# A change to a kernel

A Trainium2 kernel in raw Bass. Each change is traced through the code before it is run; then its result is given, and at the end why.

## The inputs

From the reference program:

~~~python
D_MODEL = 1024
BATCH = 1
SEQ = 256
DEPTH = 1
GLA_HEADS = 4
GLA_DK = 128
GLA_DV = 256
GLA_RANK = 16
GLA_TAU = 16.0
GLA_CHUNK = 64
MOBA_HEADS = 8
MOBA_DH = 64
MOBA_BLOCK = 256
MOBA_TOPK = 3
MOBA_Q_CHUNK = 16
REL_BUCKETS = 32
REL_MAX_DIST = 128
D_FF = 2816
CONV_W = 3
EPS = 1e-6
N_BRANCHES = 2
NEG_INF = -1e30
GLA_QK_W = GLA_HEADS * GLA_DK
GLA_V_W = GLA_HEADS * GLA_DV
MOBA_W = MOBA_HEADS * MOBA_DH
IN_SPLITS = (GLA_QK_W, GLA_QK_W, GLA_V_W, GLA_V_W, GLA_RANK, MOBA_W, MOBA_W, MOBA_W, N_BRANCHES * D_MODEL)
D_IN = 2 * GLA_QK_W + 2 * GLA_V_W + GLA_RANK + 3 * MOBA_W + N_BRANCHES * D_MODEL
D_MIX = D_MODEL
SB_HEADS = 8
SB_HEAD_DIM = 64
SB_WIDTH = SB_HEADS * SB_HEAD_DIM
POOL_WINDOWS = (2, 4, 8, 16)
POOL_GROUPS = len(POOL_WINDOWS)
POOL_WIDTH = D_MIX - SB_WIDTH
POOL_GROUP_DIM = POOL_WIDTH // POOL_GROUPS
IN_PROJ_COLS = 3 * SB_WIDTH + POOL_WIDTH
Q_BLOCK = 128
N_MEM = 256
MEM_HEADS = 4
MEM_HEAD_DIM = D_MODEL // MEM_HEADS
N_EXPERTS = 32
TOP_K = 4
def setup_inputs(seed=0):
    out = dict(first_inputs(seed))
    for name, value in second_inputs(seed + 1).items():
        if name != "x":
            out[name + "_2"] = value
    for name, value in third_inputs(seed + 2).items():
        if name != "x":
            out[name + "_3"] = value
    return out
def setup_inputs(seed=0):
    import zlib
    import numpy as np
    out = dict(_drawn_inputs(seed))
    spreads = {}
    factors = {'g_mem_q_2': 3.033,
     'b_expert_in_2': 5.637,
     'b_expert_out_2': 5.234,
     'l0_ffn1_norm_3': 3.948,
     'l0_a_q_norm_3': 8.0,
     'l0_a_k_norm_3': 8.0,
     'l0_idx_k_norm_3': 4.017,
     'l0_b_q_norm_3': 6.838,
     'l0_b_k_norm_3': 7.09,
     'l0_b_lq1_3': 3.402,
     'l0_b_lk1_3': 4.471,
     'l0_b_subln_3': 5.632,
     'l0_mem_norm_3': 8.0,
     'l0_mem_src_norm_3': 8.0,
     'l0_mem_q_norm_3': 8.0,
     'l0_mem_k_norm_3': 8.0,
     'l0_ffn2_norm_3': 7.668,
     'l1_ffn1_norm_3': 8.0,
     'l1_mix_norm_3': 8.0,
     'l1_c_q_norm_3': 8.0,
     'l1_c_k_norm_3': 8.0,
     'l1_c_rel_bias_3': 2.872,
     'l1_mem_norm_3': 8.0,
     'l1_mem_src_norm_3': 8.0,
     'l1_mem_q_norm_3': 8.0,
     'l1_mem_k_norm_3': 8.0,
     'l1_ffn2_norm_3': 28.255}
    for name, (base, spread) in spreads.items():
        noise = np.random.default_rng([zlib.crc32(name.encode()), seed]).standard_normal(out[name].shape)
        drawn = base * np.exp(spread * noise) if base else spread * noise
        out[name] = jnp.asarray(drawn.astype(out[name].dtype))
    for name, factor in factors.items():
        out[name] = (out[name] * factor).astype(out[name].dtype)
    return out
~~~

## The kernel

This version passes the check below. Parts that the changes do not touch are left out, as marked.

~~~python
import math
from contextlib import ExitStack
import numpy as np
import concourse.bass as bass
from concourse import mybir
F32 = mybir.dt.float32
ALU = mybir.AluOpType
ACT = mybir.ActivationFunctionType
AX_X = mybir.AxisListType.X
P = 128
T = 256
D = 1024
KT = D // P
CH = 4096
SLOTS = 5
# ... lines 16 to 19 left out
LOT = 64
# ... lines 21 to 26 left out
    at, out = 0, {}
# ... lines 28 to 167 left out
        self.filled, self.emptied = filled, emptied
        self.fills, self.of = [0] * 8, {}
    def begin(self, pe, key, bank):
        n = self.fills[bank]
        if n:
            pe.wait_ge(self.emptied[bank], n)
        self.fills[bank] += 1
        self.of[key] = (bank, n)
        return bank
    def skip(self, bank, times):
        self.fills[bank] += times
    def wait_filled(self, eng, key):
        bank, n = self.of[key]
        eng.wait_ge(self.filled[bank], n + 1)
        return bank
    def wait_emptied(self, eng, key):
        bank, n = self.of[key]
        eng.wait_ge(self.emptied[bank], n + 1)
def build(nc, stream, small_d, const_d, onehot_d, x_d, mem2_d, mem3_d, b_down_d, tables_d, out_d):
    n_chunks = stream.shape[0]
    with ExitStack() as ctx:
        def sb(name, cols, parts=P):
            return ctx.enter_context(nc.sbuf_tensor(f"sb_{name}", [parts, cols], F32))
        W = [sb(f"weights{s}", CH) for s in range(SLOTS)]
        X, H, SQ = sb("x", KT * T), sb("h", KT * T), sb("squares", KT * T)
        Q, K, O, R = sb("q", KT * T), sb("k", KT * T), sb("o", KT * T), sb("r", KT * T)
        V = sb("v", 3072)
        A = sb("a", 8192)
        EX, TR = sb("ex", 1024), sb("tr", 1024)
        RSTD, RSTD_X, BOTH_GAINS = sb("rstd", T + 2), sb("rstd_x", T), sb("both_gains", 18)
        ST, SM, REV = sb("stats", 64), sb("softmax_stats", 32), sb("reversal", P)
        NUMS = ctx.enter_context(nc.sbuf_tensor("sb_numbers", [P, 1 + MORE_LOTS], mybir.dt.int32))
        small, const = sb("small", N_SMALL), sb("const", N_CONST)
        PS = [ctx.enter_context(nc.psum_tensor(f"ps{b}", [P, 512], F32)) for b in range(8)]
        sems = {}
        def sem(name):
            if name not in sems:
                sems[name] = ctx.enter_context(nc.semaphore(name))
            return sems[name]
        banks = Banks([sem(f"bank{b}_filled") for b in range(8)], [sem(f"bank{b}_emptied") for b in range(8)])
        loaded = [sem(f"slot{s}_loaded") for s in range(SLOTS + 1)]
# ... lines 209 to 215 left out
        def tile(buf, i, n=1):
            return buf[:, i * T:(i + n) * T]
        def tiles(buf, n, first=0):
# ... lines 219 to 221 left out
        FACTOR, TOKEN_FACTOR = RSTD[:, 0:T], [RSTD[:, T + t:T + t + 1] for t in range(2)]
# ... lines 223 to 227 left out
        MOE_FIRST = 35 + 14
        MOE_CHUNKS = 6
        def full(name, src, gain, dst, eps=eps6):
# ... lines 231 to 239 left out
        def norm_done(eng, name):
            norm_part(eng, name, norm_parts(name) - 1)
# ... lines 242 to 254 left out
        norm(dict(name="n_gla", src=O, n=8, group=2, mat=ones, inv=1 / 256, eps=eps6, gain=gain_of("gla_out"), dst=O))
# ... lines 256 to 260 left out
        norm(dict(name="n_sb", src=O, n=4, group=4, mat=ones, inv=1 / 512, eps=eps5, gain=gain_of("g_sb"), dst=O))
        norm(dict(name="n_pool", src=O[:, 4 * T:], n=4, group=4, mat=ones, inv=1 / 512, eps=eps5,
                  gain=gain_of("g_pool"), dst=O[:, 4 * T:]))
# ... lines 264 to 281 left out
        norm(dict(name="l0_nik", src=R[:, 4 * T:], n=1, group=1, mat=block64, inv=1 / 64, eps=eps6,
                  gain=lambda i: S("idx_k"), dst=R[:, 4 * T:]))
        norm(dict(name="l0_nsub", src=O[:, 4 * T:], n=4, group=1, mat=ones, inv=1 / 128, eps=eps6,
                  gain=gain_of("b_subln", False), dst=O[:, 4 * T:]))
        def half(buf, first, h, lo=0, n=T):
# ... lines 287 to 320 left out
        GLA = dict(EP=A[:, 4096:5120], EN=A[:, 5120:6144], KE=A[:, 6144:7168], KTOK=A[:, 7168:8192],
# ... lines 322 to 344 left out
        PAIR = 2 * LOT
# ... lines 346 to 351 left out
        PAIR_CHUNKS = [(s, c) for c in range(MOE_CHUNKS) for s in range(2)]
# ... lines 353 to 359 left out
        class Lots:
# ... lines 361 to 363 left out
            def sem(self, name):
                return sem(f"{self.tag}_{name}")
            def fill(self, i, bank, k):
                return i * PAIR_FILLS[bank] + (self.base[bank] + k)
            def wait_filled(self, eng, i, fill):
                eng.wait_ge(self.filled[fill[0]], self.fill(i, *fill) + 1)
            def wait_emptied(self, eng, i, fill):
                eng.wait_ge(self.emptied[fill[0]], self.fill(i, *fill) + 1)
        first_lots = Lots("expert", banks.filled, banks.emptied, [0] * 4, loaded, [0] * (SLOTS + 1), released)
        more_lots = Lots("more", [sem(f"more_bank{b}_filled") for b in range(4)],
                         [sem(f"more_bank{b}_emptied") for b in range(4)], [1] * 4,
                         [sem(f"more_slot{i}_loaded") for i in range(SLOTS + 1)], [0] * (SLOTS + 1), sem("more_chunks_released"))
        MORE, MORE_OFF, MORE_POS = O[0:E, 416:448], O[:, 448:464], O[:, 464:468]
# ... lines 377 to 385 stand in the diff
        DOWNS = ["w_down", "l0_ffn1_down", "l0_ffn2_down", "l1_ffn1_down", "l1_ffn2_down"]
        DOWN_BANK = {1: 4, 5: 5, 2: 6, 6: 7, 4: 3, 3: 1, 7: 2}
        ACT_SUMS = [R[:, i * 1024:(i + 1) * 1024] for i in range(2)]
        PARTIAL = [V[:, 2048:2560], V[:, 2560:3072]]
        block = ctx.enter_context(nc.Block())
        @block.tensor
        def _(pe):
            chunk = [0]
            pending = [0]
# ... lines 395 to 401 stand in the diff
                    pending[0] = 0
                    ins.then_inc(released, 1)
                    return None
                return ins
            def next_chunk():
                c = chunk[0]
                chunk[0] += 1
                moe_end = MOE_FIRST + MOE_CHUNKS * E
                if c < MOE_FIRST:
                    slot, nth = c % SLOTS, c // SLOTS
                else:
                    slot = (c - moe_end) % SLOTS
                    nth = (c - moe_end) // SLOTS + loads_before_tail[slot]
                pe.wait_ge(loaded[slot], 16 * (nth + 1))
                last_load[0] = (slot, nth)
                return W[slot]
            def end_chunk():
                pending[0] = 1
# ... lines 420 to 423 left out
            def fm(name, src, chunks, pairs=False, norm=None, between={}):
# ... lines 425 to 491 left out
            def tm(name, src, chunks, cols=512, at=0, between={}):
                for c in range(chunks):
                    w = next_chunk()
                    for t in range(2):
                        b = ring_bank((name, 2 * c + t))
                        for k in range(KT):
                            ins = mm(PS[b][:, 0:cols], src[k][:, t * P:(t + 1) * P],
                                     w[:, k * 512 + at:k * 512 + at + cols], k == 0, k == KT - 1)
                        ins.then_inc(banks.filled[b], 1)
                        if t:
                            end_chunk()
                        if 2 * c + t in between:
                            between[2 * c + t]()
# ... lines 505 to 533 left out
            def late_sums(name):
                b = ring_bank((name, 0))
                pe.wait_ge(sem("squares_summed"), LATE[name] + 1)
                if name == "n_mix":
                    pe.wait_ge(sem("const_loaded"), 16)
                if name != "n_moe":
                    mm(PS[b][:, 0:T], ones, tile(SQ, 0), True, False, True)
                for t in range(2):
                    ins = mm(PS[b][:, T + t:T + t + 1], SQ[:, t * P:(t + 1) * P], ones[:, 0:1],
                             name == "n_moe" and t == 0, True, True)
                ins.then_inc(banks.filled[b], 1)
# ... lines 545 to 561 left out
            def sums(name):
                n = NORMS[name]
                begin_norm(name)
                groups = n["n"] // n["group"]
                for u in range(-(-groups // 2)):
                    b = ring_bank((name, u))
                    for g in range(2 * u, min(2 * u + 2, groups)):
                        for k in range(n["group"]):
                            i = g * n["group"] + k
                            if i % 2 == 0:
                                pe.wait_ge(sem("norm_squares"), squares_number[name] + i // 2 + 1)
                            ins = mm(PS[b][:, (g % 2) * T:(g % 2 + 1) * T], n["mat"],
                                     tile(SQ, g * n["group"] + k), k == 0, k == n["group"] - 1)
                    ins.then_inc(banks.filled[b], 1)
# ... lines 576 to 659 left out
            def seven_products(name, c):
# ... lines 661 to 664 left out
                n_combined = combined_number[name, c] = len(combined_number)
                t1, t2, t4 = COMBINED[c % 2]
                s1, s2, s3, s4 = TOKEN_SUMS
                common, second, fifth, fourth = [banks.begin(pe, (name, part, c), 4 * (c % 2) + i)
                                                 for i, part in enumerate(("common", "second", "fifth", "fourth"))]
                def raw(k_half, n_half):
                    return lambda k, m: w[:, (4 * k_half + k) * 512 + n_half * T + m * P:(4 * k_half + k) * 512 + n_half * T + m * P + P]
                def combined(t):
                    return lambda k, m: t[:, k * T + m * P:k * T + m * P + P]
                def tokens(t_half, k_half):
                    return lambda k: H[:, (4 * k_half + k) * T + t_half * P:(4 * k_half + k) * T + t_half * P + P]
                def summed(s):
                    return lambda k: s[:, k * P:(k + 1) * P]
                def product(b, weights, moving, begins=False, ends=False):
                    for m in range(2):
                        for k in range(4):
                            ins = mm(PS[b][:, m * P:(m + 1) * P], weights(k, m), moving(k), begins and m == k == 0,
                                     ends and k == 3, True)
# ... lines 683 to 689 stand in the diff
                pe.wait_ge(sem("kept"), 3 * g + 1)
                product(common, combined(t2), summed(s2)).then_inc(sem("products"), 1)
                product(fourth, combined(t4), tokens(1, 1), begins=True, ends=True).then_inc(banks.filled[fourth], 1)
                pe.wait_ge(sem("kept"), 3 * g + 2)
                product(fifth, raw(1, 1), summed(s4), ends=True).then_inc(banks.filled[fifth], 1)
                pe.wait_ge(sem("kept"), 3 * g + 3)
                product(common, raw(0, 1), summed(s3), ends=True).then_inc(banks.filled[common], 1)
                end_chunk()
            def down_seven(name, ready):
                for c, tiles_ in enumerate(DOWN_TILES):
                    w = next_chunk()
                    seven_at[name, c] = last_load[0]
                    n_combined = combined_number[name, c] = len(combined_number)
                    half_n, first, last = len(tiles_) // 2, c == 0, c == len(DOWN_TILES) - 1
                    pe.wait_ge(sem(ready), tiles_[-1] + 1)
                    t1, t2, t4 = COMBINED[(c + 1) % 2]
                    s1, s2, s3, s4 = [ACT_SUMS[c % 2][:, i * T:(i + 1) * T] for i in range(4)]
                    def raw(k_half, n_half):
                        at = lambda k, m: (k_half * half_n + k) * D + n_half * 512 + m * P
                        return lambda k, m: w[:, at(k, m):at(k, m) + P]
                    def combined(t):
                        return lambda k, m: t[:, k * 512 + m * P:k * 512 + m * P + P]
                    def tokens(t_half, k_half):
                        at = lambda k: (tiles_[0] + k_half * half_n + k) * T + t_half * P
                        return lambda k: A[:, at(k):at(k) + P]
                    def summed(s):
                        return lambda k: s[:, k * P:(k + 1) * P]
# ... lines 717 to 723 left out
                            pe.wait_ge(sem("combined"), 4 * n_combined + 4)
# ... lines 725 to 1041 left out
                def begin(fill):
                    pe.wait_ge(L.emptied[fill[0]], L.fill(i, *fill))
                    return PS[fill[0]]
                def weights():
                    n = used[0]
                    used[0] += 1
                    slot = moe_order[n % MOE_CHUNKS]
                    pe.wait_ge(L.loaded[slot], (i * 2 + (n // MOE_CHUNKS + L.loaded_base[slot] + 1)) * 16)
                    return moe_slots[slot]
# ... lines 1051 to 1150 left out
            spread(last=True)
            ring[0] = 0
# ... lines 1153 to 1161 stand in the diff
                    for k in range(KT):
                        ins = mm(PS[b][:, 0:T], w[:, k * 512:k * 512 + P], h[k], k == 0, k == KT - 1)
# ... lines 1164 to 1173 left out
                    for u in range(2):
                        banks.wait_emptied(pe, ("iq", u))
                    for t in range(2):
                        for hp in range(0, 4, 2):
                            bs = [banks.begin(pe, ("idx", t, hp + m), 4 + hp + m) for m in range(2)]
                            for j in range(2):
                                for m, b in enumerate(bs):
                                    hh = index_head(hp + m, j)
                                    r0 = 64 * (hh % 2)
                                    ins = mm(PS[b][:, j * T:j * T + (t + 1) * P], half(R, 0, hh, t * P, P),
                                             R[r0:r0 + 64, 4 * T:4 * T + (t + 1) * P], True, True)
                                    if j:
# ... lines 1186 to 1193 stand in the diff
                            bs = [ring_bank(("diff", "logits", i, m)) for m in range(2)]
                            for b in bs:
                                for t in range(2):
                                    mm(PS[b][:, keys(True, t)], REV[:, :], A[:, (8 + i) * 512:(9 + i) * 512][:, keys(True, t)],
# ... lines 1198 to 1213 left out
                        if i >= 2:
                            hh = i - 2
                            values("diff", dict(causal=True, dh=128, v=lambda h_, s: V[:, s * 1024 + 512 + P * h_:s * 1024 + 640 + P * h_]),
                                   hh, tr(hh), lambda: banks.wait_emptied(pe, ("diff", "turned", hh)))
                    sums("l0_nsub")
                    pe.wait_ge(sem("dsa_mask"), 2)
                    softmax_pairs("dsa")
# ... lines 1221 to 1228 stand in the diff
                down(f"{l}_w_out", tiles(O, 8), {1: lambda: pe.wait_ge(sem("subln_scaled"), 1)} if l == "l0" else {},
                     between={1: lambda: sums(f"{l}_nmk")})
# ... lines 1231 to 1233 left out
        def _(act):
            steps = [0]
            def link(ins):
                steps[0] += 1
                ins.then_inc(sem("act_steps"), 1)
                act.wait_ge(sem("act_steps"), steps[0])
            def copy_scaled(key, dst, factor):
                b = banks.wait_filled(act, key)
                act.activation(dst, PS[b][:, :], ACT.Identity, scale=factor).then_inc(banks.emptied[b], 1)
            def copy(key, dst, src=lambda b: PS[b][:, :], func=ACT.Copy, scale=1.0):
                b = banks.wait_filled(act, key)
                act.activation(dst, src(b), func, scale=scale).then_inc(banks.emptied[b], 1)
# ... lines 1246 to 1248 left out
            def copies_v(name, chunks, width, at=0, rounds=None, late=False):
                for c, t in rounds or [(c, t) for c in range(chunks) for t in range(2)]:
                    dst = V[:, t * width + at + c * 512:t * width + at + (c + 1) * 512]
                    if late:
                        copy_scaled((name, 2 * c + t), dst, TOKEN_FACTOR[t])
                    else:
                        copy((name, 2 * c + t), dst)
# ... lines 1256 to 1259 left out
            def squares_only(name, ready):
                n = NORMS[name]
                if last_norm[0]:
                    squares_free(act, last_norm[0])
                last_norm[0] = name
                for part in range(norm_parts(name)):
                    ready(act, part)
                    cols = slice(2 * part * T, min(2 * part + 2, n["n"]) * T)
                    if "first" in n:
                        for i in (2 * part, 2 * part + 1):
                            act.activation(tile(SQ, i), tile(n["src"], i), ACT.Square, scale=n["first"]["gain"](i))
# ... lines 1271 to 1284 stand in the diff
                cols = slice(T if name == "n_moe" else 0, T if name == "n_memkv2" else T + 2)
                act.activation(n.get("factors", RSTD)[:, cols], PS[b][:, cols], ACT.Sqrt, bias=n["eps"],
                               scale=n["inv"]).then_inc(banks.emptied[b], 1)
            def first_root(name):
                n = NORMS[name]
                b = banks.wait_filled(act, (n["first"]["name"], 0))
                act.activation(RSTD_X[:, :], PS[b][:, 0:T], ACT.Sqrt, bias=n["first"]["eps"],
                               scale=n["inv"]).then_inc(banks.emptied[b], 1)
            def token_factors(name):
                act.wait_ge(sem("factors"), LATE[name] + 1)
            def exps(slot, b, causal, factor=None):
                for t in range(2):
                    cols = keys(causal, t)
                    ins = act.activation(ex(slot)[:, cols], PS[b][:, cols], ACT.Exp, bias=stat("nmax", slot)[:, t:t + 1],
                                         scale=factor[:, t:t + 1] if factor is not None else 1.0,
# ... lines 1300 to 1344 left out
            def x_ready(name):
                return lambda eng, part: x_part_added(eng, name, part)
            def swiglu(l, nth, before):
# ... lines 1348 to 1354 left out
                def keep(i, b):
                    act.activation(KEPT[i], PS[b][:, 0:T], ACT.Copy).then_inc(sem("kept"), 1)
# ... lines 1357 to 1362 left out
                for c in range(1, BY_SEVEN):
# ... lines 1364 to 1368 left out
                    act.wait_ge(sem("products"), 3 * g + 1)
# ... lines 1370 to 1372 left out
                    act.wait_ge(sem("products"), 3 * g + 2)
                    if c > 1:
                        banks.wait_emptied(act, (name, "common", c - 1))
# ... lines 1376 to 1378 left out
                    act.wait_ge(sem("products"), 3 * g + 3)
                    if c > 1:
                        banks.wait_emptied(act, (name, "fifth", c - 1))
# ... lines 1382 to 1389 left out
            def memory(l, qn, before):
                name = "mem2" if l == "b2" else f"{l}_mem"
                squares_only(qn, before)
                late_root(qn)
                if l != "b2":
                    squares_only(f"{l}_nmq", x_ready(f"{name}_q"))
                    b = banks.wait_filled(act, (f"{l}_nmq", 0))
# ... lines 1397 to 1402 stand in the diff
                    act.activation(tile(H, i), tile(H, i), ACT.Identity, scale=S(f"{l}_mem_src_norm", i, i + 1)
                                   ).then_inc(sem(f"{l}_mem_scaled"), 1)
            def memory_values(l, t):
                copy_scaled((f"{l}_mem_v", t), V[:, 2048 + t * 512:2048 + (t + 1) * 512], TOKEN_FACTOR_M[t])
            squares_only("n_mix", lambda eng, part: eng.wait_ge(sem("x_loaded"), 16))
            act.wait_ge(sem("const_loaded"), 16)
            late_root("n_mix")
            for t in range(2):
                b = banks.wait_filled(act, ("z", t))
                t1 = GLA["T1"][:, t * 512:(t + 1) * 512]
                link(act.activation(t1, PS[b][:, :], ACT.Abs))
                link(act.activation(t1, t1, ACT.Exp, scale=-1.0))
                act.activation(t1, t1, ACT.Ln, bias=1.0).then_inc(sem("gla_softplus"), 1)
# ... lines 1416 to 1422 left out
            for u in range(2):
                b = banks.wait_filled(act, ("cum", u))
                act.activation(GLA["EP"][:, u * 512:(u + 1) * 512], PS[b][:, :], ACT.Exp, scale=1 / 16).then_inc(sem("gla_exp"), 1)
# ... lines 1426 to 1538 left out
            def before(eng, part):
                banks.wait_filled(eng, ("moe", 3))
                banks.wait_emptied(eng, ("moe", part))
            for l in ("l0", "l1"):
# ... lines 1543 to 1554 stand in the diff
                    squares_only("l0_nik", lambda eng, part: banks.wait_emptied(eng, "ik"))
                    roots("l0_nik")
                    for u in range(2):
                        banks.wait_emptied(act, ("iq", u))
# ... lines 1559 to 1567 left out
                    for i in range(4 + 2):
                        for m in range(2 if i < 4 else 0):
                            act.wait_ge(sem("diff_max"), 2 * i + m + 1)
                            b, _ = banks.of[("diff", "logits", i, m)]
# ... lines 1572 to 1592 left out
        def _(dve):
            steps = [0]
            def link(ins):
                steps[0] += 1
                ins.then_inc(sem("dve_steps"), 1)
                dve.wait_ge(sem("dve_steps"), steps[0])
# ... lines 1599 to 1603 left out
            def norm_out(name):
                n = NORMS[name]
                groups = n["n"] // n["group"]
# ... lines 1607 to 1613 stand in the diff
                                                       op0=ALU.mult, op1=ALU.mult)
                        if i % 2 or i == n["n"] - 1:
                            ins.then_inc(sem("norm_results"), 1)
            def add_part(name, i, scale=1.0):
                b = banks.wait_filled(dve, (name, i))
                dve.scalar_tensor_tensor(out=tile(X, 2 * i, 2), in0=PS[b][:, :], scalar=scale, in1=tile(X, 2 * i, 2),
# ... lines 1620 to 1623 left out
            def late_norm(name, x_part, meanwhile=lambda: None):
# ... lines 1625 to 1690 left out
            def scale_units(name, dst, units, scale=None):
                for u in units:
                    scale_pair((name, u), tile(dst, 2 * u, 2), scale)
# ... lines 1694 to 1734 left out
            def maxima(b, slot, causal):
# ... lines 1736 to 1744 stand in the diff
                    token_steps[0] += 1
                    dve.tensor_tensor(dst, a, b, op).then_inc(done, 1)
                    dve.wait_ge(done, token_steps[0])
            def combine(name, c):
                slot, nth = seven_at[name, c]
                dve.wait_ge(loaded[slot], 16 * (nth + 1))
                part = lambda k, n: W[slot][:, :].rearrange("p (k n) -> p k n", n=512)[:, 4 * k:4 * k + 4, n * T:(n + 1) * T]
                t1, t2, t4 = [t.rearrange("p (k n) -> p k n", n=T) for t in COMBINED[c % 2]]
                combine_parts(part, t1, t2, t4, combined_number[name, c])
            def combine_parts(part, t1, t2, t4, g):
                done = sem("combined")
                dve.tensor_tensor(t1, part(0, 1), part(0, 0), ALU.subtract).then_inc(done, 1)
                dve.tensor_tensor(part(0, 1), part(1, 1), part(0, 1), ALU.subtract).then_inc(done, 1)
                dve.wait_ge(done, 4 * g + 1)
# ... lines 1759 to 1764 stand in the diff
                slot, nth = seven_at[name, c]
                dve.wait_ge(loaded[slot], 16 * (nth + 1))
                weights = W[slot][:, 0:len(tiles_) * D].rearrange("p (k n) -> p k n", n=D)
                t1, t2, t4 = [t[:, 0:half_n * 512].rearrange("p (k n) -> p k n", n=512) for t in COMBINED[(c + 1) % 2]]
                combine_parts(lambda k, n: weights[:, k * half_n:(k + 1) * half_n, n * 512:(n + 1) * 512], t1, t2, t4,
                              combined_number[name, c])
                dve.wait_ge(sem(acts), tiles_[-1] + 1)
                tokens = A[:, tiles_[0] * T:(tiles_[-1] + 1) * T].rearrange("p (k t) -> p k t", t=T)
                part = lambda t, k: tokens[:, k * half_n:(k + 1) * half_n, t * P:(t + 1) * P]
                s1, s2, s3, s4 = [ACT_SUMS[c % 2][:, i * T:i * T + half_n * P].rearrange("p (k t) -> p k t", t=P) for i in range(4)]
                done = sem("acts_summed")
                for dst, a, b, op in ((s1, part(1, 0), part(1, 1), ALU.add), (s2, s1, part(0, 0), ALU.subtract),
                                      (s3, part(0, 0), part(1, 0), ALU.subtract), (s4, part(0, 1), s2, ALU.subtract)):
                    act_steps[0] += 1
                    dve.tensor_tensor(dst, a, b, op).then_inc(done, 1)
                    dve.wait_ge(done, act_steps[0])
# ... lines 1781 to 1818 left out
                def prepare():
                    norm_done(dve, f"{l}_n{nth}")
                    sum_tokens()
                    combine(name, 1)
# ... lines 1823 to 1844 left out
                    dve.wait_ge(sem("kept"), 3 * g + 1)
                    add((name, "second", c), KEPT[0], gates, 0).then_inc(banks.emptied[b], 1)
                    b = banks.wait_filled(dve, (name, "fifth", c))
                    dve.wait_ge(sem("kept"), 3 * g + 3)
# ... lines 1849 to 2180 left out
            first_lots_pair(LAST_PAIR)
# ... lines 2182 to 2193 stand in the diff
                bt = A[:, 0:heads * 512].rearrange("p (h q k) -> p h q k", h=heads, q=2)
                dve.memset(bt[64:128, :, 0, 64:P], NEG).then_inc(sem(f"bias{nb}_masked"), 1)
                dve.memset(bt[64:128, :, 1, 192:T], NEG).then_inc(sem(f"bias{nb}_masked"), 1)
                if l == "l0":
                    dve.tensor_tensor(LAM[:, 0:64], S("lam", 0, 64), S("lam", 64, 128), ALU.mult)
                    link(dve.tensor_tensor(LAM[:, 64:128], S("lam", 128, 192), S("lam", 192, 256), ALU.mult))
                    dve.tensor_reduce(ST[:, 22:24], LAM.rearrange("p (a b) -> p a b", a=2), AX_X, ALU.add).then_inc(sem("lam_sums"), 1)
                    dve.wait_ge(sem("lam_exp"), 1)
# ... lines 2202 to 2207 stand in the diff
                    for t in range(2):
                        ins = dve.tensor_scalar(IDX_W[:, t * 8:t * 8 + 8], PS[b][:, t * 8:t * 8 + 8], TOKEN_FACTOR[t],
                                                8 ** -0.5 * 0.125, ALU.mult, ALU.mult)
                    ins.then_inc(banks.emptied[b], 1)
                    scale_units("iq", R, [0])
# ... lines 2213 to 2354 left out
        def _(pool):
# ... lines 2356 to 2363 left out
            def load_bias(i, n, ready):
                ready()
                dst = A[:, 0:n * 512].rearrange("p (h q k) -> p h q k", h=n, q=2)
                for t in range(2):
                    src = bass.AP(tensor=tables_d.tensor, offset=i * 16 * TAB + P - P * t, ap=[[1, P], [TAB, n], [1, T]])
                    pool.dma_start(dst[:, :, t, :], src).then_inc(sem(f"bias{i}_loaded"), 16)
# ... lines 2370 to 2376 left out
            pool.dma_start(O[:, :], mem3_d).then_inc(sem("n_mem3_loaded"), 16)
            pool.wait_ge(sem("spread_cleared"), 1)
            pool.dma_start(Y_TOK[0:E, :], b_down_d).then_inc(sem("b_down_loaded"), 16)
            for l in ("l0", "l1"):
# ... lines 2381 to 2389 stand in the diff
def arrays_of(inputs):
    const, onehot = constants()
# ... lines 2392 to 2410 left out
~~~

## The check

Each version is built for the chip and then run in the instruction-level simulator with its race detector on. The run must end, and the outputs must be finite and agree with the reference within bounds. A version can fail by a data race, a semaphore race, a deadlock, NaN or inf, wrong values, a read of memory that it has not written, or a refusal by the build. The simulator fills memory that was never written with NaN and refuses most reads of bytes that still belong to an earlier tile.

## Change 1, to the kernel above

~~~diff
--- before.py
+++ after.py
@@ -377,9 +377,15 @@
         MORE_OH, MORE_W, MORE_E = O[0:E, 768:816], O[0:E, 816:832], O[0:E, 832:848]
         def index_head(pair, j):
             return 4 * (pair // 2) + pair % 2 + 2 * j
-        SCORE, LEFT, LAM = A[:, 6144:6656], A[:, 6656:7168], A[:, 7168:7296]
+        SCORE, LEFT, LAM = A[:, 6144:6656], A[:, 6656:7168], R[:, 5 * T:5 * T + 128]
         COMBINED = [(Q[:, 0:1024], Q[:, 1024:2048], K[:, 0:1024]), (K[:, 1024:2048], O[:, 0:1024], O[:, 1024:2048])]
         TOKEN_SUMS, KEPT = [V[:, i * 512:(i + 1) * 512] for i in range(4)], [V[:, (8 + i) * T:(9 + i) * T] for i in range(4)]
+        PROJECTED = [("q", 1), ("k", 0), ("k", 1), ("v", 0), ("v", 1)]
+        FOUR_SPARE = [O[:, 0:1024], O[:, 1024:2048], V[:, 2048:3072], EX[:, :]]
+        SUMS_AT = {"l0": A[:, 6144:8192], "l1": R[:, 0:2048]}
+        PROJECT_KEPT = [TR[:, i * T:(i + 1) * T] for i in range(4)]
+        def project_buffers(i):
+            return [FOUR_SPARE[(3 * i + j) % 4] for j in range(3)]
         BY_SEVEN = FT // 2
         seven_at, seven_number, combined_number = {}, {}, {}
         DOWN_TILES = [range(4 * c, 4 * c + 4) for c in range(4)] + [range(16, 18), range(18, 22)]
@@ -395,7 +401,7 @@
             ring = [0]
             norm_count, squares_count = [0], [0]
             half_used = [None]
-            last_load, sevens = [None], [0]
+            last_load, sevens, token_sets = [None], [0], [0]
             def mm(out, lhsT, rhs, start, stop, skip=False):
                 ins = pe.matmul(out, lhsT, rhs, start=start, stop=stop, skip_group_check=skip)
                 if pending[0]:
@@ -683,7 +689,55 @@
                     return ins
                 product(common, raw(0, 0), tokens(0, 0), begins=True).then_inc(sem("products"), 1)
                 if c == 1:
-                    pe.wait_ge(sem("tokens_summed"), 4 * (g // (BY_SEVEN - 1) + 1))
+                    token_sets[0] += 1
+                    pe.wait_ge(sem("tokens_summed"), 4 * token_sets[0])
+                pe.wait_ge(sem("combined"), 4 * n_combined + 4)
+                product(fifth, combined(t1), summed(s1), begins=True).then_inc(sem("products"), 1)
+                product(second, raw(1, 0), tokens(0, 1), begins=True, ends=True).then_inc(banks.filled[second], 1)
+                pe.wait_ge(sem("kept"), 3 * g + 1)
+                product(common, combined(t2), summed(s2)).then_inc(sem("products"), 1)
+                product(fourth, combined(t4), tokens(1, 1), begins=True, ends=True).then_inc(banks.filled[fourth], 1)
+                pe.wait_ge(sem("kept"), 3 * g + 2)
+                product(fifth, raw(1, 1), summed(s4), ends=True).then_inc(banks.filled[fifth], 1)
+                pe.wait_ge(sem("kept"), 3 * g + 3)
+                product(common, raw(0, 1), summed(s3), ends=True).then_inc(banks.filled[common], 1)
+                end_chunk()
+            def project_seven(l, i):
+                part, c = PROJECTED[i]
+                name, by_token = f"{l}_{part}", part == "v"
+                g = sevens[0]
+                sevens[0] += 1
+                w = next_chunk()
+                seven_at[name, c], seven_number[name, c] = last_load[0], g
+                n_combined = combined_number[name, c] = len(combined_number)
+                t1, t2, t4 = project_buffers(i)
+                s1, s2, s3, s4 = [SUMS_AT[l][:, j * 512:(j + 1) * 512] for j in range(4)]
+                common, fifth, second, fourth = [banks.begin(pe, (name, role, c), 4 + j if i % 2 == 0 else 7 - j)
+                                                 for j, role in enumerate(("common", "fifth", "second", "fourth"))]
+                def raw(k_half, n_half):
+                    at = lambda k: (4 * k_half + k) * 512 + n_half * T
+                    return lambda k: w[:, at(k):at(k) + T]
+                def combined(t):
+                    return lambda k: t[:, k * T:(k + 1) * T]
+                def tokens(t_half, k_half):
+                    at = lambda k: (4 * k_half + k) * T + t_half * P
+                    return lambda k: H[:, at(k):at(k) + P]
+                def summed(s):
+                    return lambda k: s[:, k * P:(k + 1) * P]
+                def product(b, weights, moving, begins=False, ends=False):
+                    if by_token:
+                        for k in range(4):
+                            ins = mm(PS[b][:, 0:T], moving(k), weights(k), begins and k == 0, ends and k == 3, True)
+                        return ins
+                    for m in range(2):
+                        for k in range(4):
+                            ins = mm(PS[b][:, m * P:(m + 1) * P], weights(k)[:, m * P:(m + 1) * P], moving(k),
+                                     begins and m == k == 0, ends and k == 3, True)
+                    return ins
+                product(common, raw(0, 0), tokens(0, 0), begins=True).then_inc(sem("products"), 1)
+                if i == 0:
+                    token_sets[0] += 1
+                    pe.wait_ge(sem("tokens_summed"), 4 * token_sets[0])
                 pe.wait_ge(sem("combined"), 4 * n_combined + 4)
                 product(fifth, combined(t1), summed(s1), begins=True).then_inc(sem("products"), 1)
                 product(second, raw(1, 0), tokens(0, 1), begins=True, ends=True).then_inc(banks.filled[second], 1)
@@ -1153,9 +1207,14 @@
             for l in ("l0", "l1"):
                 swiglu(l, 1)
                 begin_norm(f"{l}_nmix")
-                fm(f"{l}_q", h, 2, norm=f"{l}_nmix", between={0: lambda: late_sums(f"{l}_nmix")})
-                fm(f"{l}_k", h, 2, between={0: lambda: sums(f"{l}_nq")})
-                tm(f"{l}_v", h, 2, between={0: lambda: sums(f"{l}_nk")})
+                fm(f"{l}_q", h, 1, norm=f"{l}_nmix", between={0: lambda: late_sums(f"{l}_nmix")})
+                project_seven(l, 0)
+                project_seven(l, 1)
+                sums(f"{l}_nq")
+                project_seven(l, 2)
+                project_seven(l, 3)
+                sums(f"{l}_nk")
+                project_seven(l, 4)
                 if l == "l0":
                     w = next_chunk()
                     b = ring_bank("ik")
@@ -1186,8 +1245,8 @@
                                         ins.then_inc(banks.filled[b], 1)
                     norm_done(pe, "l0_nq")
                     norm_done(pe, "l0_nk")
-                    for u in range(4):
-                        banks.wait_emptied(pe, ("l0_v", u))
+                    for c in range(2):
+                        banks.wait_emptied(pe, ("l0_v", "common", c))
                     pe.wait_ge(sem("bias1_masked"), 2)
                     for i in range(4 + 2):
                         if i < 4:
@@ -1221,8 +1280,8 @@
                     banks.wait_emptied(pe, ("dsa", "out", 3))
                 else:
                     norm_done(pe, "l1_nk")
-                    for u in range(4):
-                        banks.wait_emptied(pe, ("l1_v", u))
+                    for c in range(2):
+                        banks.wait_emptied(pe, ("l1_v", "common", c))
                     pe.wait_ge(sem("bias2_masked"), 2)
                     softmax_pairs("band", lambda p: layer_memory_half(l, p - 2) if 2 <= p <= 9 else None)
                     banks.wait_emptied(pe, ("band", "out", 7))
@@ -1271,14 +1330,19 @@
                         act.activation(R[:, cols], n["src"][:, cols], ACT.Square).then_inc(sem("norm_squares"), 1)
                     else:
                         act.activation(SQ[:, cols], n["src"][:, cols], ACT.Square).then_inc(sem("norm_squares"), 1)
-            def roots(name):
+            def logs_and_exps():
+                act.add_instruction(mybir.InstLoadActFuncSet(act_func_set_id=6, name=nc.get_next_instruction_name(),
+                                                             engine=mybir.EngineType.Activation, ins=[], outs=[]))
+            def roots(name, units=None):
                 n = NORMS[name]
                 groups = n["n"] // n["group"]
-                for u in range(-(-groups // 2)):
+                logs_and_exps()
+                for u in range(-(-groups // 2)) if units is None else units:
                     g = min(2, groups - 2 * u)
                     b = banks.wait_filled(act, (name, u))
-                    act.activation(tile(SQ, 2 * u, g), PS[b][:, 0:g * T], ACT.Sqrt, bias=n["eps"],
-                                   scale=n["inv"]).then_inc(banks.emptied[b], 1)
+                    sums_ = tile(SQ, 2 * u, g)
+                    link(act.activation(sums_, PS[b][:, 0:g * T], ACT.Ln, bias=n["eps"], scale=n["inv"]))
+                    act.activation(sums_, sums_, ACT.Exp, scale=-0.5).then_inc(banks.emptied[b], 1)
             def late_root(name):
                 n = NORMS[name]
                 b = banks.wait_filled(act, (name, 0))
@@ -1397,6 +1461,33 @@
                     act.activation(RQ, PS[b][:, 0:8], ACT.Sqrt, bias=NORMS[f"{l}_nmq"]["eps"],
                                    scale=1.0).then_inc(banks.emptied[b], 1)
                 softmax(name)
+            def project_kept(l, i, meanwhile=lambda: None):
+                part, c = PROJECTED[i]
+                name, g = f"{l}_{part}", seven_number[f"{l}_{part}", c]
+                last_part, last_c = PROJECTED[i - 1]
+                def keep(j, b, ins_sem):
+                    if part == "v":
+                        ins = act.activation(PROJECT_KEPT[j], PS[b][:, 0:T], ACT.Identity, scale=TOKEN_FACTOR[(0, 1, 0, 1)[j]])
+                    else:
+                        ins = act.activation(PROJECT_KEPT[j], PS[b][:, 0:T], ACT.Copy)
+                    ins.then_inc(ins_sem, 1)
+                def last_read(role):
+                    if i:
+                        banks.wait_emptied(act, (f"{l}_{last_part}", role, last_c))
+                common, _ = banks.of[name, "common", c]
+                fifth, _ = banks.of[name, "fifth", c]
+                act.wait_ge(sem("products"), 3 * g + 1)
+                last_read("second")
+                keep(0, common, sem("kept"))
+                act.wait_ge(sem("products"), 3 * g + 2)
+                last_read("common")
+                keep(1, fifth, sem("kept"))
+                meanwhile()
+                act.wait_ge(sem("products"), 3 * g + 3)
+                last_read("fifth")
+                keep(2, common, sem("kept"))
+                fourth = banks.wait_filled(act, (name, "fourth", c))
+                keep(3, fourth, banks.emptied[fourth])
             def memory_gains(l):
                 act.wait_ge(sem(f"{l}_mem_loaded"), 16)
                 for i in range(KT):
@@ -1543,12 +1634,17 @@
                 swiglu(l, 1, before)
                 squares_only(f"{l}_nmix", x_ready(f"{l}_ffn1_down"))
                 late_root(f"{l}_nmix")
-                squares_only(f"{l}_nq", x_ready(f"{l}_q"))
+                project_kept(l, 0)
+                project_kept(l, 1)
+                squares_only(f"{l}_nq", lambda eng, part: banks.wait_emptied(eng, (f"{l}_q", part)) if part < 2 else
+                             eng.wait_ge(sem(f"{l}_q_scaled"), part - 1))
+                project_kept(l, 2)
                 roots(f"{l}_nq")
-                squares_only(f"{l}_nk", x_ready(f"{l}_k"))
-                copies_v(f"{l}_v", 2, 1024, rounds=[(0, 0)], late=True)
-                roots(f"{l}_nk")
-                copies_v(f"{l}_v", 2, 1024, rounds=[(0, 1), (1, 0), (1, 1)], late=True)
+                token_factors(f"{l}_nmix")
+                project_kept(l, 3)
+                squares_only(f"{l}_nk", lambda eng, part: eng.wait_ge(sem(f"{l}_k_scaled"), part + 1))
+                project_kept(l, 4, lambda: roots(f"{l}_nk", (0, 1)))
+                roots(f"{l}_nk", (2, 3))
                 if l == "l0":
                     act.wait_ge(sem("lam_sums"), 1)
                     act.activation(ST[:, 24:26], ST[:, 22:24], ACT.Exp).then_inc(sem("lam_exp"), 1)
@@ -1607,7 +1703,6 @@
                 for u in range(-(-groups // 2)):
                     banks.wait_emptied(dve, (name, u))
                     g = min(2, groups - 2 * u)
-                    link(dve.reciprocal(tile(SQ, 2 * u, g), tile(SQ, 2 * u, g)))
                     for i in range(2 * u * n["group"], (2 * u + g) * n["group"]):
                         ins = dve.scalar_tensor_tensor(out=n["dst"][:, i * T:(i + 1) * T], in0=n["src"][:, i * T:(i + 1) * T],
                                                        scalar=n["gain"](i), in1=tile(SQ, i // n["group"]),
@@ -1736,9 +1831,9 @@
                 for t in range(2):
                     ins = dve.tensor_reduce(stat("max", slot)[:, t:t + 1], PS[b][:, keys(causal, t)], AX_X, ALU.max)
                 link(ins)
-            def sum_tokens():
+            def sum_tokens(sums_=TOKEN_SUMS):
                 part = lambda t, k: H[:, :].rearrange("p (k t) -> p k t", t=T)[:, 4 * k:4 * k + 4, t * P:(t + 1) * P]
-                s1, s2, s3, s4 = [s.rearrange("p (k t) -> p k t", t=P) for s in TOKEN_SUMS]
+                s1, s2, s3, s4 = [s.rearrange("p (k t) -> p k t", t=P) for s in sums_]
                 done = sem("tokens_summed")
                 for dst, a, b, op in ((s1, part(1, 0), part(1, 1), ALU.add), (s2, s1, part(0, 0), ALU.subtract),
                                       (s3, part(0, 0), part(1, 0), ALU.subtract), (s4, part(0, 1), s2, ALU.subtract)):
@@ -1759,6 +1854,52 @@
                 dve.tensor_tensor(t2, part(1, 1), t1, ALU.subtract).then_inc(done, 1)
                 dve.wait_ge(done, 4 * g + 3)
                 dve.tensor_tensor(t4, part(1, 0), t2, ALU.subtract).then_inc(done, 1)
+            def project_combine(l, i):
+                part, c = PROJECTED[i]
+                slot, nth = seven_at[f"{l}_{part}", c]
+                dve.wait_ge(loaded[slot], 16 * (nth + 1))
+                quarter = lambda k, n: W[slot][:, :].rearrange("p (k n) -> p k n", n=512)[:, 4 * k:4 * k + 4, n * T:(n + 1) * T]
+                t1, t2, t4 = [t.rearrange("p (k n) -> p k n", n=T) for t in project_buffers(i)]
+                done, g, n = sem("combined"), seven_number[f"{l}_{part}", c], combined_number[f"{l}_{part}", c]
+                dve.tensor_tensor(t1, quarter(0, 1), quarter(0, 0), ALU.subtract).then_inc(done, 1)
+                dve.tensor_tensor(quarter(0, 1), quarter(1, 1), quarter(0, 1), ALU.subtract).then_inc(done, 1)
+                dve.wait_ge(done, 4 * n + 1)
+                if i:
+                    dve.wait_ge(sem("products"), 3 * g - 1)
+                dve.tensor_tensor(t2, quarter(1, 1), t1, ALU.subtract).then_inc(done, 1)
+                dve.wait_ge(done, 4 * n + 3)
+                if i:
+                    dve.wait_ge(sem("products"), 3 * g)
+                dve.tensor_tensor(t4, quarter(1, 0), t2, ALU.subtract).then_inc(done, 1)
+            def project_out(l, i):
+                part, c = PROJECTED[i]
+                name, buf = f"{l}_{part}", {"q": Q, "k": K, "v": V}[part]
+                g = seven_number[name, c]
+                by_tile = lambda ap: ap.rearrange("p (m t) -> p m t", m=2)
+                def out(role, kept, t, n):
+                    b, _ = banks.of[name, role, c]
+                    if part == "v":
+                        at = t * 1024 + c * 512 + n * T
+                        return dve.scalar_tensor_tensor(out=V[:, at:at + T], in0=PS[b][:, 0:T], scalar=TOKEN_FACTOR[t],
+                                                        in1=PROJECT_KEPT[kept], op0=ALU.mult, op1=ALU.add)
+                    return dve.tensor_tensor(by_tile(tile(buf, 4 * c + 2 * n, 2))[:, :, t * P:(t + 1) * P],
+                                             by_tile(PS[b][:, 0:T]), by_tile(PROJECT_KEPT[kept]), ALU.add)
+                b = banks.wait_filled(dve, (name, "second", c))
+                dve.wait_ge(sem("kept"), 3 * g + 1)
+                out("second", 0, 0, 0).then_inc(banks.emptied[b], 1)
+                b = banks.wait_filled(dve, (name, "fifth", c))
+                dve.wait_ge(sem("kept"), 3 * g + 3)
+                out("fifth", 2, 0, 1).then_inc(banks.emptied[b], 1)
+                b = banks.wait_filled(dve, (name, "common", c))
+                banks.wait_emptied(dve, (name, "fourth", c))
+                out("common", 3, 1, 0)
+                out("common", 1, 1, 1).then_inc(banks.emptied[b], 1)
+                banks.wait_emptied(dve, (name, "common", c))
+                if part != "v":
+                    factor = FACTOR.unsqueeze(1).broadcast_to([P, 2, T])
+                    for n in range(2):
+                        unit = by_tile(tile(buf, 4 * c + 2 * n, 2))
+                        dve.tensor_tensor(unit, unit, factor, ALU.mult).then_inc(sem(f"{name}_scaled"), 1)
             def down_sums(name, c, acts):
                 tiles_ = DOWN_TILES[c]
                 half_n = len(tiles_) // 2
@@ -2182,12 +2323,17 @@
             x_part = x_added_part("moe")
             for l in ("l0", "l1"):
                 swiglu(l, 1, x_part)
-                late_norm(f"{l}_nmix", seven_added(f"{l}_ffn1_down", 0.5))
-                scale_units(f"{l}_q", Q, range(4))
-                scale_units(f"{l}_k", K, [0])
+                def prepare():
+                    norm_done(dve, f"{l}_nmix")
+                    sum_tokens([SUMS_AT[l][:, j * 512:(j + 1) * 512] for j in range(4)])
+                    project_combine(l, 0)
+                late_norm(f"{l}_nmix", seven_added(f"{l}_ffn1_down", 0.5), prepare)
+                scale_units(f"{l}_q", Q, range(2))
+                for i in range(3):
+                    project_combine(l, i + 1)
+                    project_out(l, i)
                 norm_out(f"{l}_nq")
-                scale_units(f"{l}_k", K, range(1, 4))
-                norm_out(f"{l}_nk")
+                project_combine(l, 4)
                 nb = {"l0": 1, "l1": 2}[l]
                 heads = {"l0": T5_HEADS, "l1": BAND_HEADS}[l]
                 dve.wait_ge(sem(f"bias{nb}_loaded"), 32)
@@ -2202,6 +2348,10 @@
                     link(dve.tensor_tensor(ST[:, 28:29], ST[:, 25:26], ST[:, 24:25], ALU.subtract))
                     LAMBDA_INIT = 0.8 - 0.6 * math.exp(-0.3 * 0)
                     link(dve.tensor_scalar(ST[:, 29:30], ST[:, 28:29], -LAMBDA_INIT, None, ALU.add))
+                project_out(l, 3)
+                norm_out(f"{l}_nk")
+                project_out(l, 4)
+                if l == "l0":
                     b = banks.wait_filled(dve, "ik")
                     dve.tensor_tensor(tile(R, 4), PS[b][:, 0:T], FACTOR, ALU.mult).then_inc(banks.emptied[b], 1)
                     b = banks.wait_filled(dve, "iw")
@@ -2381,9 +2531,8 @@
                 n = {"l0": 1, "l1": 2}[l]
                 load_bias(n, {"l0": T5_HEADS, "l1": BAND_HEADS}[l],
                           lambda: banks.wait_filled(pool, (f"{l}_ffn1_down", 3)))
-                for name, units in (("iq", 2),) if l == "l0" else (("l1_v", 4),):
-                    for u in range(units):
-                        banks.wait_filled(pool, (name, u))
+                for key in [("iq", 0), ("iq", 1)] if l == "l0" else [("l1_v", "common", 1)]:
+                    banks.wait_filled(pool, key)
                 pool.dma_start(H[:, :], mem3_d).then_inc(sem(f"{l}_mem_loaded"), 16)
             x_added(pool, "l1_ffn2_down")
             store()
~~~

### Trace

1. The hunks, in the diff's order.
- Names: `LAM` moves to R[:, 1280:1408]. New names are `PROJECTED`, `FOUR_SPARE` (two O halves, V[2048:3072], EX), `SUMS_AT`, `PROJECT_KEPT` (TR) and `project_buffers`.
- PE state: `token_sets` is added. The `tokens_summed` wait counts sets instead of deriving the number from `g`.
- PE: new `project_seven` uses banks 4 to 7 and semaphores `products`, `combined`, `kept`, `filled`.
- PE layer loop: one `fm` chunk, then five `project_seven` calls with `sums` of nq and nk between them.
- PE waits on `l0_v`/`l1_v` now name ("common", c).
- ACT: `roots` uses Ln then Exp(-0.5) after an explicit table load, and takes a `units` list. New `project_kept`. The layer sequence is rewritten.
- DVE: `norm_out` loses its reciprocal. `sum_tokens` takes buffers. `project_combine` and `project_out` are new. The layer sequence is rewritten.
- Pool: the wait before H is reloaded names ("l1_v", "common", 1).

2. `LAM` and the sums. For l0 the sums fill A[6144:8192], where the old `LAM` at 7168 lay. The new `LAM` R[1280:1408] lies above `tile(R, 4)` = R[1024:1280] and above the iq tiles R[0:1024]. The bias load writes A[0:n*512]; the diff logits read up to `(9 + i) * 512` with i = 3, which is 6144, so the l0 load with 12 heads would end exactly where the sums start. For l1 the sums are in R, whose earlier use as `ACT_SUMS` ended with the down projection that nmix needs. No overlap is found.

3. Do the rotating buffers get overwritten while PE reads them? Trips: i=0 uses spares 0,1,2; i=1 uses 3,0,1; i=2 uses 2,3,0; i=3 uses 1,2,3; i=4 uses 0,1,2.
- i=1: t2 takes spare 0, which was t1 of i=0, read by the second product. `dve.wait_ge(sem("products"), 3 * g - 1)` is 3*g0+2, which that product raises. t4 takes spare 1, t2 of i=0, guarded by 3*g0+3.
- i=2: t1 takes spare 2, t4 of i=0. `project_out(l, 0)` precedes it on DVE and waits for "fourth" emptied, which follows its filling.
- i=4: t1 takes spare 0, t4 of i=2, after `project_out(l, 2)`. t2 and t4 have the same guards as before.
This closes for every trip.

4. Counters. `combined_number` is assigned in PE order 0..4, and DVE issues `project_combine` in the order 0, 1, 2, 3, 4. Each raises `combined` by four, matching `4 * n_combined + 4`. `project_seven` raises `products` three times (common, fifth, common), and `project_kept` raises `kept` three times, with the fourth copy raising `banks.emptied[fourth]`. One token set is added per layer on each side. The printed counts agree.

5. Banks. Even i: common 4, fifth 5, second 6, fourth 7. Odd i: common 7, fifth 6, second 5, fourth 4. All four `banks.begin` calls stand before the first product, so trip i cannot issue any product until all four banks of trip i-1 are emptied. "second", "fifth" and "common" are emptied only by `project_out(l, i-1)` on DVE. For i=1, DVE does `project_combine(l, 1)`, needing only products of trip 0, then `project_out(l, 0)`; that runs. Trip 2 needs `project_out(l, 1)`, and trip 3 needs `project_out(l, 2)`. Both are in the DVE loop and follow combines whose products come from earlier trips.

6. Do the norm sums take a bank that trip 2 needs before ACT empties it? `sums(f"{l}_nq")` goes through `ring_bank`, whose lines are left out, and `roots(f"{l}_nq")` stands after `project_kept(l, 2)`. If the ring stays in banks 0 to 3, nothing blocks. The printed lines do not settle this, so it carries no weight.

7. What must happen before trip 4 in l0? PE, at `project_seven(l, 4)`, begins bank 4 (previously "fourth" of trip 3, emptied by ACT's `keep(3, ...)`), then bank 5. For i=3 and j=2 ("second"), 7 - 2 = 5, so bank 5 last held ("l0_v", "second", 0). Its emptying is `out("second", 0, 0, 0).then_inc(banks.emptied[b], 1)` inside `project_out(l, 3)` on DVE.

8. Where is `project_out(l, 3)` on DVE? After `norm_out(f"{l}_nq")` and `project_combine(l, 4)` come the bias wait and the two memsets. Then, for l0, come the LAM multiplications, the reduction that raises `lam_sums`, and `dve.wait_ge(sem("lam_exp"), 1)`, followed by two links. Only after these does the added `project_out(l, 3)` stand. DVE therefore needs `lam_exp` at 1 before it can empty bank 5.

9. Who raises `lam_exp`? ACT, by `act.activation(ST[:, 24:26], ST[:, 22:24], ACT.Exp).then_inc(sem("lam_exp"), 1)`. It follows `project_kept(l, 4, lambda: roots(f"{l}_nk", (0, 1)))` and `roots(f"{l}_nk", (2, 3))` in ACT's program. The first wait of `project_kept(l, 4)` is `act.wait_ge(sem("products"), 3 * g + 1)`, with g the number of trip 4. That value is met only by trip 4's first product.

10. The three heads in l0:
- PE: blocked at `banks.begin` for bank 5, until DVE runs `project_out(l, 3)`.
- DVE: blocked at `lam_exp` >= 1, until ACT passes trip 4's copies.
- ACT: blocked at `products` >= 3*g4+1, until PE issues trip 4's first product.

Is there another source for any of them? The only printed increment of `lam_exp` is the one in step 9. Could an earlier total satisfy `products`? It rises three per g, and trips through 3 leave it at 3*g4, one short. Could bank 5's wait be met by older fills? `pe.wait_ge(self.emptied[bank], n)` uses the number of all previous fills, trip 3's included, so it is one short too. Each engine executes its waits in program order; the Trainium skill's architecture overview gives each engine its own instruction stream. The cycle has no exit.

11. Was this cycle present before? The removed code had ACT copying v through ring banks by `copies_v`, with each copy emptying its bank on ACT itself. DVE's wait for `lam_exp` therefore held nothing that v needed. The change makes DVE empty v's banks after that wait, which creates the loop.

12. Remaining places. `norm_out` without the reciprocal matches `roots`, since Exp(-0.5*Ln(x)) is already the inverse root; the link between Ln and Exp orders the in-place read. PSUM operands: `project_out` takes one PSUM input and one SBUF input from TR, within the VectorE rule. `project_kept` reads PSUM on ACT, which is legal. The H reload in l1 waits for the last product of trip 4, and matmuls complete in program order by the Trainium skill's TensorE page, so every PE read of H is past.

13. Weighing. The ring question of step 6 is only possible. The cycle of steps 7 to 10 is certain on every schedule, in the first layer, and no output can be stored after it. The forecast is that the run stops with PE, DVE and ACT waiting on one another in l0.

Verdict before the run: it deadlocks (chance of passing: 3 in 100).

### Result

The version deadlocked.

~~~text
DeadlockException: Deadlock detected!
simulate(): machine quiescent with 7 timeline(s) still parked — deadlock:
  Core 0: PE waits for DVE, DVE waits for ACT, ACT waits for PE.
  The program has branches, so an instruction said to be still to come may never run.
  Core 0: PE is stuck at I-4519 (EventSemaphore, just before kernel.py:406): bank5_emptied (Sem113) is 24 and must be >= 25. DVE I-13393 (TensorScalarPtr, kernel.py:1883) would add 1, but comes 3 instructions after I-13387, where DVE is stuck; 42 more instructions would add to it.
  Core 0: DVE is stuck at I-13387 (TensorTensor, kernel.py:2348): lam_exp (Sem215) is 0 and must be >= 1. ACT I-10249 (Activation, kernel.py:1650) would add 1, but comes 17 instructions after I-10220, where ACT is stuck.
  Core 0: ACT is stuck at I-10220 (EventSemaphore, just before kernel.py:1470): products (Sem170) is 42 and must be >= 43. PE I-4523 (Matmult, kernel.py:406) would add 1, but comes 4 instructions after I-4519, where PE is stuck; 107 more instructions would add to it.
  Core 0: SP is stuck at I-16128 (FusedRegOps, just before kernel.py:2443): chunks_released (Sem122) is 263 and must be >= 264. PE I-4554 (Matmult, kernel.py:406) would add 1, but comes 30 instructions after I-4519, where PE is stuck; 70 more instructions would add to it.
  Core 0: PL is stuck at I-16003 (EventSemaphore, just before kernel.py:2536): bank1_filled (Sem101) is 92 and must be >= 93. PE I-4596 (Matmult, kernel.py:406) would add 1, but comes 70 instructions after I-4519, where PE is stuck; 43 more instructions would add to it.
~~~

## Trying a fix

Steps 7 to 10 name this cycle. PE lacks `bank5_emptied` 25 (has 24), which `project_out(l, 3)` raises; DVE lacks `lam_exp` 1 (has 0); ACT lacks `products` 43 (has 42). The repair moves `project_out(l, 3)` ahead of the `lam_exp` wait, needing nothing from trip 4.

~~~diff
--- before.py
+++ after.py
@@ -2335,4 +2335,5 @@
                 norm_out(f"{l}_nq")
                 project_combine(l, 4)
+                project_out(l, 3)
                 nb = {"l0": 1, "l1": 2}[l]
                 heads = {"l0": T5_HEADS, "l1": BAND_HEADS}[l]
@@ -2349,5 +2350,4 @@
                     LAMBDA_INIT = 0.8 - 0.6 * math.exp(-0.3 * 0)
                     link(dve.tensor_scalar(ST[:, 29:30], ST[:, 28:29], -LAMBDA_INIT, None, ALU.add))
-                project_out(l, 3)
                 norm_out(f"{l}_nk")
                 project_out(l, 4)
~~~

DVE now empties trip 3's second, fifth and common banks on waits met by trip 3 alone, so PE can start trip 4. ACT then passes its copies and both `roots` calls and reaches `lam_exp`, whose `lam_sums` DVE raises without ACT. Counts and order among the `project_out` calls stay the same. The remaining risk is a race or a wrong value that the deadlock hid, notably in buffers and ring banks whose lines are left out. Chance of passing: 83 in 100.

The patched version passed the check.

The run confirms that the moved `project_out(l, 3)` ends the deadlock, and that no second fault shows in this check; the patched version was not run on a chip. The words "whose `lam_sums` DVE raises without ACT" are too strong: before `lam_sums` the moved `project_out(l, 3)` waits for `kept` and for the emptying of the fourth bank, which ACT raises. Those are trip 3's copies, which ACT makes before it waits for trip 4, so no cycle arises. The patch cures the fault and keeps the change. It gives up running the bias memsets and `LAM` work ahead of trip 3's output, in l1 too for the memsets, where no `lam_exp` wait stands. No other printed place needs the same move.

## Why change 1 failed

The deciding rule comes from the code's waits and from the Trainium skill's architecture overview: each engine has its own instruction stream, and engines synchronize only through semaphores. An engine that stands at a wait cannot run a later instruction, so an emptying placed behind a wait is held until that wait is met.

In the passing kernel the same `lam_exp` wait was harmless, because `copies_v` emptied v's banks on ACT. A chip would hang as well (not run).

The trace in hindsight. Steps 7 to 10 decided it, and the message reports the same three heads. SP and PL are stuck too, each waiting for a later PE instruction, so they are followers.

Step 6 rested on left-out `ring_bank` lines. In the failing run PE got past `sums(f"{l}_nq")` and trip 2, and the patched version passes with that order unchanged, so the doubt is settled for this check. Step 2 used 12 heads without a printed `T5_HEADS`; the patched version keeps that placement and passes. It also keeps the buffer rotation of step 3.

To carry over. When emptying a PSUM bank, or any other increment, moves to another engine or behind another wait, list every wait ahead of it in that engine's program. Check that none is met only by work that needs the increment, or by work that stands behind such work in another engine's program, as the `lam_exp` activation stands behind ACT's copies of trip 4.
